# A change to a kernel

A Trainium2 kernel in raw Bass. Each change is traced through the code before it is run; then its result is given, and at the end why.

## The inputs

From the reference program:

~~~python
D_MODEL = 1024
BATCH = 1
SEQ = 512
DEPTH = 2
N_MIXERS = 2
HEAD_DIM = 64
ROPE_THETA = 10000.0
NORM_EPS = 1e-6
Q_BLOCK = 128
NSA_Q_HEADS = D_MODEL // HEAD_DIM
NSA_KV_HEADS = 4
NSA_GROUP = NSA_Q_HEADS // NSA_KV_HEADS
CMP_BLOCK = 32
CMP_STRIDE = 16
CMP_HIDDEN = 4 * HEAD_DIM
SEL_BLOCK = 64
SEL_TOPK = 8
SEL_Q_CHUNK = 32
NSA_WINDOW = 512
NSA_IN = NSA_Q_HEADS * HEAD_DIM + 6 * NSA_KV_HEADS * HEAD_DIM + 3 * NSA_Q_HEADS
SWA_Q_HEADS = D_MODEL // HEAD_DIM
SWA_KV_HEADS = 2
SWA_GROUP = SWA_Q_HEADS // SWA_KV_HEADS
SWA_WINDOW = 128
SWA_IN = SWA_Q_HEADS * HEAD_DIM + 2 * SWA_KV_HEADS * HEAD_DIM
MLP_HIDDEN = 4 * D_MODEL
DEPTH_2 = 1
N_MEM = 256
MIX_WIDTH = D_MODEL
POOL_WIDTH = MIX_WIDTH // 2
POOL_GROUPS = 4
POOL_GROUP_DIM = POOL_WIDTH // POOL_GROUPS
POOL_WINDOWS = (2, 4, 8, 16)
GLA_VALUE_WIDTH = MIX_WIDTH - POOL_WIDTH
GLA_KEY_WIDTH = GLA_VALUE_WIDTH // 2
GLA_HEADS = 4
GLA_DK = GLA_KEY_WIDTH // GLA_HEADS
GLA_DV = GLA_VALUE_WIDTH // GLA_HEADS
def setup_inputs(seed=0):
    out = dict(first_inputs(seed))
    for name, value in second_inputs(seed + 1).items():
        if name != "x":
            out[name + "_2"] = value
    return out
def setup_inputs(seed=0):
    import zlib
    import numpy as np
    out = dict(_drawn_inputs(seed))
    spreads = {}
    factors = {'nsa_phi_b1': 8.0,
     'nsa_phi_b2': 4.213,
     'swa_sinks': 4.701,
     'norm_mix_w_2': 2.809,
     'pool_scale_2': 6.114,
     'gk_b_2': 5.683,
     'gla_norm_w_2': 7.009,
     'norm_xattn_w_2': 8.0,
     'norm_mem_w_2': 8.0,
     'norm_ffn_w_2': 3.079,
     'ffn_conv_b_2': 26.8}
    for name, (base, spread) in spreads.items():
        noise = np.random.default_rng([zlib.crc32(name.encode()), seed]).standard_normal(out[name].shape)
        drawn = base * np.exp(spread * noise) if base else spread * noise
        out[name] = __import__('jax').numpy.asarray(drawn.astype(out[name].dtype))
    for name, factor in factors.items():
        out[name] = (out[name] * factor).astype(out[name].dtype)
    return out
~~~

## The kernel

This version passes the check below. Parts that the changes do not touch are left out, as marked.

~~~python
from contextlib import ExitStack
import concourse.bass as bass
import numpy as np
from concourse import mybir
F32 = mybir.dt.float32
F32R = mybir.dt.float32r
I32 = mybir.dt.int32
ALU = mybir.AluOpType
ACT = mybir.ActivationFunctionType
X = mybir.AxisListType.X
P = 128
D = 1024
S = 512
DC = D // P
SC = S // P
HD = 64
HEADS = D // HD
GROUPS = 4
NCMP = (S - 32) // 16 + 1
# ... lines 20 to 23 left out
RING = 4
# ... lines 25 to 33 left out
FF_GROUPS = (8, 8, 6)
# ... lines 35 to 39 left out
FIRST = {}
_n = 0
for _name, _count in STAGES:
    FIRST[_name] = _n
# ... lines 44 to 62 left out
def place_of_units():
    n = {name: FIRST[name] for name, _ in STAGES}
    of = list(range(UNITS))
# ... lines 66 to 72 stand in the diff
    stage("ffn", ((0, 16), (32, 8), (16, 16), (52, 8), (40, 12), (60, 8)))
    assert sorted(of) == list(range(UNITS))
    return of
PLACE = place_of_units()
class Plan:
    def __init__(self, name, before=None):
        self.name, self.nsa = name, name == "nsa"
        self.blocks, self.turns, self.copies = BLOCKS[name], TURNS[name], COPIES[name]
        self.works = [(g, kind, j) for g in range(GROUPS) for kind, j in ORDER[name]]
# ... lines 82 to 85 left out
        scores, exps, turned = (0, 0, 0) if before is None else before.ends
        copied = dict(act=0, dve=0) if before is None else dict(before.copied)
        self.t_bank = 3 if self.nsa else 4
        self.scored, self.expd, self.turn, self.copy = [], [], [], []
        self.s_free, self.t_free, self.nth = [], [], []
        last_s, last_t, n = {}, {}, self.nth0
        for w, (g, kind, j) in enumerate(self.works):
# ... lines 93 to 122 left out
        self.after, self.values = {}, []
        for w, (g, kind, j) in enumerate(self.works):
# ... lines 125 to 140 left out
        g, kind, j = self.works[w]
# ... lines 142 to 146 left out
    def work_of(self, g, kind, j):
        return self.works.index((g, kind, j))
# ... lines 149 to 156 left out
PLAN_NSA = Plan("nsa")
PLAN_SWA = Plan("swa", PLAN_NSA)
LAG = 2
ROTS = (8, 8, 4, 4, 4, 4, 8, 4, 4, 4, 4)
def rot_count(index):
    return 16 * sum(ROTS[i] for i in range(index % 2, index + 1, 2))
class Count:
    def __init__(self, sem, start=0):
        self.sem, self.base, self.turn, self.per, self.inner = sem, start, None, 0, 0
    def add(self, n=1):
# ... lines 167 to 190 left out
def build(nc, src, out):
    ctx = ExitStack()
    sb0 = (nc.sbuf_base + 63) // 64 * 64
    def at(name, kib, shape, dt=F32):
        return nc.alloc_sbuf_tensor_at(name, shape, dt, offset=sb0 + int(kib * KB))
    def sem(name):
        return ctx.enter_context(nc.semaphore(name))
    def scratch(name, shape):
        return nc.dram_tensor(name, shape, F32, kind="Internal").ap()
    ps = ctx.enter_context(nc.psum_tensor("ps", [P, 8, S], F32))
    x = at("x", 0, [P, DC, S])
    ah = at("ah", 16, [P, DC, S], F32R)
    al = at("al", 32, [P, DC, S], F32R)
    y = at("y", 48, [P, DC, S])
    raw = at("raw", 64, [P, RING, DC, P])
    wh = at("wh", 80, [P, RING, DC, P], F32R)
    wl = at("wl", 96, [P, RING, DC, P], F32R)
# ... lines 208 to 213 left out
    cond = at("cond", k1 + 0.375, [P, DC])
# ... lines 215 to 219 left out
    w0 = k1 + 2.5
    assert w0 + 68 <= 207.75, w0
    def small(name):
        a, b = COL[name]
        return sm[:, a:b]
    hh = at("hh", w0, [P, DC, S], F32R)
    hl = at("hl", w0 + 16, [P, DC, S], F32R)
    ada_mlp = at("ada_mlp", w0 + 32, [P, RING, 1024])
    acc_mlp = at("acc_mlp", w0 + 48, [P, 2, 1024])
    sqs = tt[:, 2]
# ... lines 230 to 243 stand in the diff
    kc_l = at("kc_l", w0 + 63, [P, 4, 32], F32R)
    vc_f = at("vc_f", w0 + 63.5, [P, 4, HD])
    gates = at("gates", w0 + 64.5, [P, SC, P])
# ... lines 247 to 291 left out
    xq = at("xq", w0 + 40, [P, DC, S])
# ... lines 293 to 299 left out
    lo_done = sem("lo_done")
    unit_used = sem("unit_used")
    evac = sem("evac")
# ... lines 303 to 309 left out
    adb_in = [sem(f"adb_in{i}") for i in range(2)]
    adb_used = sem("adb_used")
    adc_in = [sem(f"adc_in{i}") for i in range(RING)]
    adc_used = sem("adc_used")
    ada_sum = sem("ada_sum")
# ... lines 315 to 334 left out
    rot_kept = [sem(f"rot_kept{i}") for i in range(2)]
    kc_made = sem("kc_made")
    kc_kept = sem("kc_kept")
    vc_kept = sem("vc_kept")
# ... lines 339 to 344 stand in the diff
    comp_kept = sem("comp_kept")
    gate_made = sem("gate_made")
# ... lines 347 to 351 left out
    sc_made = sem("sc_made")
# ... lines 353 to 364 left out
    pv_made = sem("pv_made")
    o_high = sem("o_high")
    o_split = sem("o_split")
# ... lines 368 to 406 left out
    ROUND = 1.5 * 2 ** 23
    PI_IN = float(np.nextafter(np.float32(np.pi), np.float32(0)))
# ... lines 409 to 419 stand in the diff
    def small_at(name):
        return lambda c: small(name)[:, c:c + 1]
# ... lines 422 to 425 left out
    def pt_free(eng, plan, n):
        if n - plan.nth0 >= 4:
            eng.wait_ge(pv_made, plan.after_work(n - 4)[1])
        elif not plan.nsa:
            for index in (9, 10):
                eng.wait_ge(rot_kept[index % 2], rot_count(index))
# ... lines 432 to 434 left out
    def _(sp):
        sp.dma_start(sm[:], src["small"]).then_inc(small_in, 16)
        sp.dma_start(pos_i[:], src["pos"]).then_inc(small_in, 16)
        def units(a, b):
            for u in range(a, b):
                if u >= RING:
                    sp.wait_ge(lo_done, u - (RING - 1))
                sp.dma_start(raw[:, u % RING].rearrange("p k m -> p (k m)"), src["units"][PLACE[u]]).then_inc(raw_in[u % RING], 16)
        def load_q(plan, g, j):
            sp.dma_start(qs[:, j].bitcast(F32), qscr[4 * g + j]).then_inc(q_in[j], 16)
# ... lines 445 to 463 stand in the diff
            sp.dma_start(ada_in2[:, n % 2], src["ada"][16 + n]).then_inc(adb_in[n % 2], 16)
        def ada_load_mlp(n):
            if n >= RING:
                sp.wait_ge(adc_used, n - RING + 1)
            sp.dma_start(ada_mlp[:, n % RING], src["ada"][16 + ADA_NSA + n]).then_inc(adc_in[n % RING], 16)
        for n in range(16):
            if n >= RING:
                sp.wait_ge(ada_first, n - RING + 1)
            sp.dma_start(ada0[:, n % RING], src["ada"][n]).then_inc(ada_in[n % RING], 16)
            if n == RING - 1:
                sp.dma_start(x[:], src["xT"]).then_inc(x_in, 16)
        sp.wait_ge(trig_made, 2)
        sp.dma_start(trscr, ang[:, 4:6]).then_inc(trig_kept, 16)
        units(0, RING)
        sp.wait_ge(trig_kept, 16)
# ... lines 479 to 494 stand in the diff
        for j in range(4):
            load_q(PLAN_NSA, 0, j)
        load_k(PLAN_NSA, 0, 1)
        units(FIRST["nsa_out"], FIRST["nsa_out"] + RING)
        sp.wait_ge(comp_kept, 16 * 5)
        sp.wait_ge(vb_clear, 1)
# ... lines 501 to 514 stand in the diff
        sp.wait_ge(rot_kept[0], rot_count(6))
        load_k(PLAN_SWA, 0, 0)
        sp.wait_ge(rot_kept[1], rot_count(7))
# ... lines 518 to 526 stand in the diff
        units(FIRST["xq"] + RING, UNITS)
        for c in range(0, DC, 2):
            sp.wait_ge(out_ready, c + 2)
            sp.dma_start(out[:, c:c + 2], ah_f[:, c:c + 2]).then_inc(out_kept, 16)
        sp.wait_ge(out_kept, 16 * DC // 2)
    @block.gpsimd
    def _(pool):
        def low(u, slot):
            pool.wait_ge(hi_done, u + 1)
            nc.gpsimd.tensor_tensor(wl[:, slot], raw[:, slot], wh[:, slot].bitcast(F32), ALU.subtract).then_inc(lo_done, 1)
# ... lines 537 to 575 left out
    def _(pe):
        done = [0]
# ... lines 578 to 580 left out
        def products(out_ap, slot, high, low, k0=0, ks=DC, first=True, last=True, ready=None):
            for k in range(ks):
                if ready is not None:
                    pe.wait_ge(ready[0], ready[1] + k + 1)
                nc.tensor.matmul(out_ap, wh[:, slot, k], high[:, k0 + k], start=first and k == 0, stop=False)
                nc.tensor.matmul(out_ap, wl[:, slot, k], high[:, k0 + k], start=False, stop=False)
                mm = nc.tensor.matmul(out_ap, wh[:, slot, k], low[:, k0 + k], start=False, stop=last and k == ks - 1)
            return mm
        def products_t(bank, slot, high, low, tokens, ready=None):
# ... lines 590 to 599 left out
        def gemm(first, count, high, low, turned=False, tokens=S, ks=DC, ready=None):
            n0 = done[0] - first
            def one(u, slot):
                n = u + n0
                bank = (slot + n0) % RING
                bank_free(n)
                pe.wait_ge(lo_done, u + 1)
                if turned:
                    mm = products_t(bank, slot, high, low, tokens, ready)
                else:
                    mm = products(ps[:, bank, 0:tokens], slot, high, low, ks=ks, ready=ready)
                mm.then_inc(unit_used, 1)
            over_units(pe, first, first + count, one)
            done[0] += count
        def gemm_pairs(first, pairs, high, low, tokens=S):
            for u in range(first, first + 2 * pairs, 2):
                n, slot = done[0], u % RING
# ... lines 617 to 630 left out
        def quarters(bank, squares_of, start, stop, tokens=S):
# ... lines 632 to 635 left out
        def spread_out(bank, inverses, tokens=S):
            rows = tokens // 4
# ... lines 638 to 642 left out
        def root_spread(slot, tokens=S):
            pe.wait_ge(inv_made, squares[0])
            spread_out(4 + (squares[0] - 1) % 2, rs[:, slot], tokens).then_inc(spread, 1)
# ... lines 646 to 655 left out
                root_spread(1, tokens)
# ... lines 657 to 663 stand in the diff
            quarters(4 + q % 2, sqs, True, False)
            pe.wait_ge(sq_made, DC * (q + 1))
            quarters(4 + q % 2, sq[:, 1], False, True).then_inc(sq_used, DC)
            gemms_squared[0] += 1
            squares[0] += 1
            root_spread(slot)
        def ada(sums, rows):
            for m in range(8):
                mm = nc.tensor.matmul(sums[:, m:m + 1], rows[:, m * P:(m + 1) * P],
                                      small("ones")[:, 0:1], start=True, stop=True)
            mm.then_inc(ada_sum, 1)
        def attention(plan):
            pe.wait_ge(evac, done[0])
            works = plan.works
            def bank_read(of):
                if of is not None:
                    what, count = of
                    pe.wait_ge(cmp_read if what == "cmp" else p_made, count)
            def bank_copied(of):
                if of is not None:
                    engine, count = of
                    pe.wait_ge(copied(engine), count)
            def score(w):
# ... lines 687 to 701 left out
                slot = plan.k_slot(g, kind)
                pe.wait_ge(k_in[slot], plan.k_loads(g))
                for i, b, col in plan.blocks:
                    bank = plan.s_bank(w, b)
                    bank_read(plan.s_free[w][bank])
                    k0, k1 = plan.keys(i)
# ... lines 708 to 716 left out
                    mm.then_inc(sc_made, 1)
            def turn(w):
# ... lines 719 to 728 left out
                pe.wait_ge(p_scaled, n + 1)
# ... lines 730 to 735 stand in the diff
                            mm = nc.tensor.transpose(ps[:, plan.t_bank + b, col + c * P:col + (c + 1) * P],
                                                     pr[:, n % 3, at0:at0 + P], small("ident"))
                    mm.then_inc(p_turned, 1)
            def value(unit):
                g, kind, pair = unit
                bank = 6 + plan.pair_of(unit) % 2
                if kind == "cmp":
                    engine, count = plan.copy[plan.work_of(g, "cmp", 0)][2]
                    pe.wait_ge(copied(engine), count)
                    pe.wait_ge(vb_in, 64)
                    nc.tensor.matmul(ps[:, bank], vb[:, g, pair * P:(pair + 1) * P], ptc[:],
                                     start=False, stop=False).then_inc(pv_made, 1)
# ... lines 748 to 754 left out
                first = kind == 0
                if first and plan.pairs + plan.pair_of(unit) >= 2:
                    pe.wait_ge(o_split, plan.pairs + plan.pair_of(unit) - 1)
# ... lines 758 to 766 left out
                mm.then_inc(pv_made, 1)
            for t in range(len(works) + LAG + 1):
                if t < len(works):
                    score(t)
                if LAG <= t < len(works) + LAG:
# ... lines 772 to 784 stand in the diff
                    gemm(u + 4, 4, ah, al)
                elif b == 7:
                    gemm_squared(u, hh, hl, 0, ready=(hid_made, hid0 + 8 * grp), midway=sums)
# ... lines 788 to 794 left out
        for part in range(2):
            pe.wait_ge(ada_first, 8 * (part + 1))
# ... lines 797 to 827 stand in the diff
            for c in range(2):
# ... lines 829 to 837 stand in the diff
        gemm(FIRST["swa_in"], 2, ah, al, ready=(a_ready, A_READY["swa_in"]))
        gemm(FIRST["swa_in"] + 2, 1, ah, al, turned=True)
        gemm(FIRST["swa_in"] + 3, 8, ah, al)
# ... lines 841 to 846 left out
        gemm(u, 7, ah, al, ready=(a_ready, A_READY["mix_in"]))
        pe.wait_ge(evac, done[0] - 6)
# ... lines 849 to 869 left out
                mm = nc.tensor.transpose(ps[:, 4 + c, i * P:(i + 1) * P], ke[:, c, i * P:(i + 1) * P], small("ident"))
# ... lines 871 to 949 left out
        for what, grp in FFN_BLOCKS:
# ... lines 951 to 954 left out
            else:
                ready = (hid_made, 64 + sum(FF_GROUPS[:grp]))
# ... lines 957 to 962 left out
    def _(dve):
# ... lines 964 to 966 left out
        units = [0]
# ... lines 968 to 975 left out
        def rms(slot, tokens=S):
# ... lines 977 to 998 left out
        def norm(src_t, gain, shift, high, low, tokens=S, root=True):
# ... lines 1000 to 1021 left out
        def bank():
            b = banks[0] % RING
            banks[0] += 1
            units[0] += 1
            dve.wait_ge(unit_used, units[0])
            return ps[:, b]
# ... lines 1028 to 1033 left out
        def banks_loop(count, one, steps=0):
# ... lines 1035 to 1044 left out
        v.tensor_copy(ident_r[:], small("ident"))
# ... lines 1046 to 1050 left out
        for half in range(2):
# ... lines 1052 to 1059 left out
        def ada_read_out(part, sums):
            link(v.tensor_tensor(mod[:, part * 8:part * 8 + 8] if isinstance(part, int) else mod[:, bass.ds(part * 8, 8)],
                                 sums,
                                 small("ada_b")[:, bass.ds(part * 8, 8)], ALU.add))
        def ada_coef(layer, which):
            def m(p):
                return mod[:, 48 * layer + 8 * p:48 * layer + 8 * p + 8]
            def g(i):
                return small("norm_g")[:, 32 * layer + 8 * i:32 * layer + 8 * i + 8]
            gain, part = {0: (0, 1), 1: (None, 0), 2: (1, 2), 3: (2, 4), 4: (None, 3), 5: (3, 5)}[which]
            if gain is None:
                link(v.tensor_copy(coef[:, layer, which], m(part)))
            else:
                link(v.scalar_tensor_tensor(out=coef[:, layer, which], in0=m(part), scalar=1.0, in1=g(gain), op0=ALU.add,
                                            op1=ALU.mult))
# ... lines 1075 to 1090 left out
        for which in range(2):
            ada_coef(0, which)
        norm(x, coef_at(0, 0), coef_at(0, 1), ah, al, root=False)
        rots = [0]
        def rotary(to, whole=False, query=False):
# ... lines 1096 to 1106 left out
            v.tensor_tensor(to[:, 3], a, sin, ALU.mult).then_inc(evac, 1)
            v.tensor_tensor(to[:, 1], b, sin, ALU.mult)
            v.tensor_tensor(to[:, 2], b, cos, ALU.mult).then_inc(evac, 1)
            dve.wait_ge(evac, banks[0])
            v.tensor_tensor(to[:, 0], to[:, 0], to[:, 1], ALU.subtract)
            v.tensor_tensor(to[:, 2], to[:, 2], to[:, 3], ALU.add).then_inc(kc_made if whole else rot_sum, 1)
# ... lines 1113 to 1117 left out
            low, high = rot_low_of(index), rot_high_of(index).bitcast(F32)
            if query:
                op = v.scalar_tensor_tensor(out=low, in0=to[:, 0:4:2], scalar=HEAD_SCALE, in1=high,
                                            op0=ALU.mult, op1=ALU.subtract)
# ... lines 1122 to 1143 stand in the diff
                op = v.scalar_tensor_tensor(out=xb_l[kind][:, j].rearrange("p (g n) -> p g n", g=4),
                                            in0=x2[:, kind, :, 2 * j:2 * j + 16 * NCMP - 15:16],
                                            scalar=small("pe")[:, 16 * kind + j:16 * kind + j + 1],
                                            in1=xb_h[kind][:, j].bitcast(F32).rearrange("p (g n) -> p g n", g=4),
                                            op0=ALU.add, op1=ALU.subtract)
            op.then_inc(xb_made, 1)
        def attention(plan):
            works = plan.works
            def maxima(w, meanwhile):
                g, kind, j = works[w]
                if kind == "cmp":
                    meanwhile()
                    dve.wait_ge(sc_made, plan.scored[w][0])
                    if g:
                        dve.wait_ge(p_turned, plan.turn[plan.work_of(g - 1, "cmp", 0)][2])
# ... lines 1159 to 1165 left out
                for c, (i, b, col) in enumerate(plan.blocks):
                    dve.wait_ge(sc_made, plan.scored[w][plan.bank_end(c)])
                    k0, k1 = plan.keys(i)
# ... lines 1169 to 1178 left out
            def factor(w):
                g, kind, j = works[w]
                dve.wait_ge(p_made, plan.expd[w][-1])
                if kind == "cmp":
# ... lines 1183 to 1186 left out
                    v.tensor_tensor(st4[:, 3].rearrange("p (i h) -> p i h", i=SC),
                                    st4[:, 2].rearrange("p (i h) -> p i h", i=SC),
                                    gates[:, :, 12 * g:12 * g + 12:3], ALU.mult).then_inc(cmp_factor, 1)
# ... lines 1190 to 1194 left out
            def copy(w):
# ... lines 1196 to 1198 left out
                n = plan.nth[w]
                for b, (engine, cols) in enumerate(plan.copies):
# ... lines 1201 to 1206 stand in the diff
                c = plan.pair_of(unit)
                dve.wait_ge(o_high, plan.pairs + c + 1)
                v.tensor_tensor(al[:, c], ps[:, 6 + c % 2], ah[:, c].bitcast(F32), ALU.subtract).then_inc(o_split, 1)
            for t in range(len(works) + LAG + 3):
                def last():
# ... lines 1212 to 1215 left out
                else:
                    last()
                if LAG <= t < len(works) + LAG:
                    copy(t - LAG)
# ... lines 1220 to 1229 stand in the diff
                if c == 2:
                    dve.wait_ge(sq_used, DC * stds[0])
                    op = v.tensor_tensor(sqs, sq[:, 0], sq[:, 1], ALU.add)
                else:
                    dve.wait_ge(sq_added, 6 * summed[0] + c - 2)
                    op = v.tensor_tensor(sqs, sq[:, (c - 1) % 2], sqs, ALU.add)
                op.then_inc(sq_added, 1)
# ... lines 1237 to 1242 stand in the diff
                def up(c):
                    k = hid[0]
                    t = rs[:, k % 2]
                    v.tensor_scalar(t, bank(), 0.0, None, ALU.max).then_inc(evac, 1)
                    dve.wait_ge(evac, banks[0])
# ... lines 1248 to 1251 left out
                def down(c):
                    if grp == 0:
# ... lines 1254 to 1275 stand in the diff
                        for which in range(5):
                            ada_coef(1, which)
                    squared_out(lambda c: v.tensor_tensor(y[:, c], bank(), y[:, c], ALU.add))
                    continue
# ... lines 1280 to 1313 stand in the diff
        v.tensor_scalar(kc_f[0:HD, :, 0:NCMP], ps[0:HD, 4, 0:4 * NCMP].rearrange("p (g n) -> p g n", g=4),
                        small("b2k")[0:HD], None, ALU.add)
        for g in range(GROUPS):
# ... lines 1317 to 1319 left out
        v.tensor_tensor(kc_l[:], kc_f[:], kc_h[:].bitcast(F32), ALU.subtract).then_inc(comp_ready, 1)
        dve.wait_ge(gate_made, 1)
# ... lines 1322 to 1341 stand in the diff
        for _ in range(4):
            rotary(pair_s, query=True)
        attention(PLAN_SWA)
# ... lines 1345 to 1350 left out
        def out_bank(o, rows=P, cols=S, scale=None):
            b = bank()[0:rows, 0:cols]
            (v.tensor_copy(o, b) if scale is None else v.tensor_scalar(o, b, scale, None, ALU.mult)).then_inc(evac, 1)
# ... lines 1354 to 1388 left out
        def values(c):
# ... lines 1390 to 1500 left out
        for what, grp in FFN_BLOCKS:
# ... lines 1502 to 1539 left out
    def _(act):
# ... lines 1541 to 1546 left out
        one = small("ones")[:, 0:1]
# ... lines 1548 to 1550 left out
        def highs(first, last):
            def high(u, slot):
                act.wait_ge(raw_in[slot], (u // RING + 1) * 16 if isinstance(u, int) else (u - slot) * 4 + 16)
                if not isinstance(u, int) or u >= RING:
                    act.wait_ge(unit_used, u - (RING - 1))
                a.copy(wh[:, slot], raw[:, slot]).then_inc(hi_done, 1)
            over_units(act, first, min(last, UNITS), high)
# ... lines 1558 to 1572 left out
        def root(slot, tokens=S):
            act.wait_ge(sq_used, squared[0])
            rows = tokens // 4
# ... lines 1576 to 1578 left out
        def highs_of_norm(high, shift=None, tokens=S):
# ... lines 1580 to 1598 left out
        def rotated(index, made_of, grp=None, branch=0):
            r = index % 2
            act.wait_ge(rot_sum, index + 1)
            if index >= 2:
                act.wait_ge(rot_kept[r], rot_count(index - 2))
            a.activation(rot_high_of(index), made_of[:, 0:4:2], ACT.Copy,
                         scale=1.0 if grp is None else HEAD_SCALE).then_inc(rot_high, 1)
            act.wait_ge(rot_made, index + 1)
            for low_part, rot in enumerate((rot_high_of(index), rot_low_of(index))):
                for half in range(2):
                    src_ap = rot[:, half].bitcast(F32)
                    if grp is not None:
                        row = 64 * low_part + 32 * half
                        act.dma_start(qscr[4 * grp:4 * grp + 4, row:row + 32], src_ap).then_inc(rot_kept[r], 16)
                        continue
                    for twice in range(2):
                        row = 64 * twice + 32 * half
                        act.dma_start(kscr[branch, :, low_part, row:row + 32], src_ap).then_inc(rot_kept[r], 16)
        def token_highs(kind):
            act.wait_ge(x2_in[kind], 32)
            if kind:
                act.wait_ge(x2_in[0], 32)
                act.wait_ge(xb_made, 1)
            for j in range(16):
                op = a.activation(xb_h[kind][:, j].rearrange("p (g n) -> p g n", g=4),
                                  x2[:, kind, :, 2 * j:2 * j + 16 * NCMP - 15:16], ACT.Identity,
                                  bias=small("pe")[:, 16 * kind + j:16 * kind + j + 1])
            op.then_inc(xb_high, 1)
        highs(4, 6)
        act.wait_ge(kc_made, 1)
        for half in range(2):
            act.dma_start(cscr[0, :, 32 * half:32 * half + 32], pair[:, 2 * half]).then_inc(kc_kept, 16)
        highs(6, 8)
        for n in range(2):
            act.wait_ge(evac, 2 + n + 1)
            act.dma_start(cscr[1, 2 * n:2 * n + 2], vtmp[:, n]).then_inc(vc_kept, 16)
# ... lines 1635 to 1652 stand in the diff
                act.dma_start(kcscr[:, part, 64 * twice:64 * twice + 64].rearrange("g d n -> d g n"),
                              tile[0:HD].bitcast(F32)).then_inc(comp_kept, 16)
        act.dma_start(vcscr.rearrange("g n d -> n g d"), vc_f[0:32]).then_inc(comp_kept, 16)
        def attention(plan):
            works = plan.works
            def exponentials(w):
# ... lines 1659 to 1668 left out
                for c, (i, b, col) in enumerate(plan.blocks):
                    act.wait_ge(nm_made, 4 * n + (plan.bank_end(c) + 1 if plan.nsa else 4))
                    k0, k1 = plan.keys(i)
# ... lines 1672 to 1691 left out
            def high(unit):
# ... lines 1693 to 1703 left out
        def mlp(name, b0, hid0):
            u = FIRST[name]
            hid = hid0
            for b, (what, grp) in enumerate(MLP_BLOCKS):
# ... lines 1708 to 1713 left out
                elif b < 7:
                    highs(u + RING, u + DC + RING)
                else:
                    highs_and_squares(u, y, b0 + UNITS_MLP - DC)
# ... lines 1718 to 1724 stand in the diff
        squares(x, (x_new, 0))
# ... lines 1726 to 1822 left out
        for what, grp in FFN_BLOCKS:
# ... lines 1824 to 1841 left out
def unit_tiles(w, order=None):
    rows, cols = w.shape
# ... lines 1844 to 1862 left out
    units = [flat(unit_tiles(np.concatenate([halves(kc, 4), vc, halves(q, HEADS), halves(ks, 4), halves(kw, 4),
                                             vs, vw, g], axis=1)))]
    for kind in range(2):
# ... lines 1866 to 1870 left out
    units.append(flat(unit_tiles(np.concatenate([halves(q, HEADS), halves(k4, 4), v], axis=1))))
# ... lines 1872 to 1886 left out
    units = np.concatenate(units)
# ... lines 1888 to 1901 left out
        b1=by_chunk(i["nsa_phi_b1"][0]), b2k=np.pad(i["nsa_phi_b2"][0, 0][:, None], ((0, HD), (0, 0))),
# ... lines 1903 to 1914 left out
    ada = i["ada_w"].reshape(2, DC, P, 6, D).transpose(0, 3, 1, 2, 4).reshape(96, P, D)
    xt = i["x"][0].T.reshape(DC, P, S).transpose(1, 0, 2)
    mem = i["mem_2"][0].T.reshape(DC, P, MEM).transpose(1, 0, 2)
    return dict(units=units, small=table, ada=ada, xT=xt, memT=mem,
                pos=np.broadcast_to(i["positions"], (P, S)))
# ... lines 1920 to 1934 left out
~~~

## The check

Each version is built for the chip and then run in the instruction-level simulator with its race detector on. The run must end, and the outputs must be finite and agree with the reference within bounds. A version can fail by a data race, a semaphore race, a deadlock, NaN or inf, wrong values, a read of memory that it has not written, or a refusal by the build. The simulator fills memory that was never written with NaN and refuses most reads of bytes that still belong to an earlier tile. The race detector takes semaphore waits and drains, with what follows from them, as order. Queue order serves between TensorE's matmuls and transposes, except in the row-tile case below; on another engine it does not order a compute instruction's write after an earlier compute instruction's read, whatever the distance. It also counts as data races, when nothing orders them, two engines on one PSUM bank and 32-partition quadrant, reads included; two matmuls from different row tiles of one tiling mode into one bank and quadrant; and two Pool instructions in which different Q7 cores both read or both write the same 16 partitions, the cores being counted from each operand's start partition. A wait on an engine's compute instruction covers its earlier compute instructions. Most reads of SBUF or PSUM bytes last written under another tensor's name are refused, padding included.

## Change 1, to the kernel above

~~~diff
--- before.py
+++ after.py
@@ -66,7 +66,8 @@
     def stage(name, runs):
         got = [n[name] + a + k for a, count in runs for k in range(count)]
         of[n[name]:n[name] + len(got)] = got
-    stage("nsa_in", ((0, 4), (12, 4), (16, 4), (20, 1), (4, 8)))
+    stage("nsa_in", [(0, 4), (12, 4), (16, 4), (4, 8)] + [(21 + 4 * kind + u, 1) for kind in range(2) for u in (0, 2, 1, 3)]
+          + [(20, 1)])
     stage("swa_in", ((8, 2), (10, 1), (0, 8)))
     for name in ("mlp0", "mlp1"):
         stage(name, [(8 * b, 8) for b in (0, 2, 1, 4, 3, 6, 5, 7)])
@@ -230,14 +231,15 @@
     ada0 = at("ada0", w0, [P, RING, 1024])
     acc0 = at("acc0", w0 + 64, [P, 1024])
     pair = at("pair", w0, [P, 4, S])
-    acc_in = at("acc_in", w0 + 36, [P, 1024])
+    acc_in = at("acc_in", 112, [P, 1024])
     rot_h = at("rot_h", w0 + 12, [P, 2, 2, S], F32R)
     rot_l = at("rot_l", w0 + 20, [P, 2, 2, S], F32R)
     vv = at("vv", w0 + 28, [P, 2, SC, 4 * HD])
     vtmp = at("vtmp", 48, [P, 2, S])
     ada_in2 = at("ada_in2", 116, [P, 2, 1024])
     xb_h = [at(f"xb_h{i}", (w0 + 44, 48)[i], [P, 16, 4 * NCMP], F32R) for i in range(2)]
-    xb_l = [at(f"xb_l{i}", (w0 + 52, w0)[i], [P, 16, 4 * NCMP], F32R) for i in range(2)]
+    xb_l = [at(f"xb_l{i}", (w0 + 52, w0 + 36)[i], [P, 16, 4 * NCMP], F32R) for i in range(2)]
+    hp = at("hp", 60, [P, 2, 2 * P])
     h1 = at("h1", w0 + 60, [P, 2, 2, 4 * NCMP])
     kc_f = at("kc_f", w0 + 62, [P, 4, 32])
     kc_h = at("kc_h", w0 + 62.5, [P, 4, 32], F32R)
@@ -339,6 +341,8 @@
     x2_in = [sem(f"x2_in{i}") for i in range(2)]
     xb_high = sem("xb_high")
     xb_made = sem("xb_made")
+    phi_turned = sem("phi_turned")
+    h1_sum = sem("h1_sum")
     h1_made = sem("h1_made")
     comp_made = sem("comp_made")
     comp_ready = sem("comp_ready")
@@ -409,11 +413,13 @@
     def kv_place(n, pair):
         return (2, 3, 6, 7)[2 * (n % 2) + n // 4], n // 2 % 2 * 256 + pair * P
     A_READY = {k: DC * i for i, k in enumerate(("nsa_in", "mlp0", "swa_in", "mlp1", "mix_in", "xq", "mem", "ffn"))}
-    BANKS_MIX_OUT = FIRST["xq"] - 4
+    BANKS_MIX_OUT = FIRST["xq"] - 6
     FFN_BLOCKS = (("up", 0), ("down", 0), ("up", 1), ("down", 1), ("up", 2), ("down", 2))
     HEAD_SCALE = HD ** -0.5
     MLP_BLOCKS = (("up", 0), ("down", 0), ("up", 1), ("down", 1), ("up", 2), ("down", 2), ("up", 3), ("down", 3))
-    ADA_NSA, ADA_MLP = 24, 56
+    ADA_NSA, ADA_MLP = 16, 64
+    ADA_WORKS = {**{w: w for w in range(8)}, **{w + 6: w for w in range(8, 16)}}
+    ADA_TURNS = {9: 0, 24: 1}
     block = ctx.enter_context(nc.Block())
     def coef_at(layer, which):
         return lambda c: coef[:, layer, which, c:c + 1]
@@ -445,19 +451,21 @@
         def load_k(plan, g, branch):
             to = plan.k_slot(g, branch)
             sp.dma_start(ks[:, to].bitcast(F32), kscr[branch, g].rearrange("h p t -> p h t")).then_inc(k_in[to], 16)
-        def next_loads(plan, g):
-            branches = (0, 1) if plan.nsa else (0,)
-            for pair in range(2):
-                for j in (2 * pair, 2 * pair + 1):
-                    sp.wait_ge(sc_made, plan.scored[plan.work_of(g, branches[-1], j)][-1])
+        def loads_during(plan):
+            for w, (g, kind, j) in enumerate(plan.works):
+                if g + 1 < GROUPS and (kind == 1 or not plan.nsa):
+                    sp.wait_ge(sc_made, plan.scored[w][-1])
+                    if not plan.nsa and j == 0:
+                        sp.wait_ge(rot_kept[(8 + g) % 2], rot_count(8 + g))
+                        load_k(plan, g + 1, 0)
                     load_q(plan, g + 1, j)
-                    if not plan.nsa and j == 0:
-                        load_k(plan, g + 1, 0)
-                    if plan.nsa and j == 1:
-                        sp.wait_ge(sc_made, plan.scored[plan.work_of(g, 0, 3)][-1])
-                        load_k(plan, g + 1, 0)
-            if plan.nsa:
-                load_k(plan, g + 1, 1)
+                    if plan.nsa and j == 3:
+                        load_k(plan, g + 1, 1)
+                elif g + 1 < GROUPS and (kind, j) == (0, 3):
+                    sp.wait_ge(sc_made, plan.scored[w][-1])
+                    load_k(plan, g + 1, 0)
+                if plan.nsa and w in ADA_WORKS and ADA_WORKS[w] + 2 < ADA_NSA:
+                    ada_load_in(ADA_WORKS[w] + 2)
         def ada_load_in(n):
             if n >= 2:
                 sp.wait_ge(adb_used, n - 1)
@@ -479,16 +487,17 @@
         sp.wait_ge(t_made, DC)
         sp.dma_start(trig[:], trscr).then_inc(trig_in, 16)
         units(RING, 8)
-        sp.wait_ge(kc_kept, 32)
-        sp.wait_ge(vc_kept, 32)
-        for kind in range(2):
+        def load_tokens(kind):
             for half in range(2):
                 sp.dma_start(x2[64 * half:64 * half + 64, kind, :, 0:S - half],
                              cscr[kind].rearrange("g d t -> d g t")[:, :, half:S]).then_inc(x2_in[kind], 16)
-        for n in range(ADA_NSA):
-            if 8 + n < FIRST["nsa_out"]:
-                units(8 + n, 9 + n)
-            ada_load_in(n)
+        units(8, 9)
+        sp.wait_ge(vc_kept, 32)
+        load_tokens(1)
+        units(9, 10)
+        sp.wait_ge(kc_kept, 32)
+        load_tokens(0)
+        units(10, FIRST["nsa_out"])
         for index in (4, 5):
             sp.wait_ge(rot_kept[index % 2], rot_count(index))
         load_k(PLAN_NSA, 0, 0)
@@ -501,14 +510,15 @@
         sp.dma_start(kcs[:].bitcast(F32), kcscr.rearrange("g h p n -> p g h n")).then_inc(kcs_in, 16)
         for j in range(4):
             sp.dma_start(vb[32 * j:32 * j + 32, :, HD * j:HD * j + HD], vcscr.rearrange("g n d -> n g d")).then_inc(vb_in, 16)
-        for g in range(GROUPS - 1):
-            next_loads(PLAN_NSA, g)
-        units(FIRST["nsa_out"] + RING, FIRST["mlp0"] + RING)
+        for n in range(2):
+            ada_load_in(n)
+        loads_during(PLAN_NSA)
+        sp.wait_ge(pv_made, len(PLAN_NSA.values))
         for n in range(ADA_MLP):
             ada_load_mlp(n)
-            u = FIRST["mlp0"] + RING + n
+            u = FIRST["nsa_out"] + RING + n
             units(u, u + 1)
-        units(FIRST["mlp0"] + RING + ADA_MLP, FIRST["swa_in"] + RING)
+        units(FIRST["nsa_out"] + RING + ADA_MLP, FIRST["swa_in"] + RING)
         sp.wait_ge(t_made, 3 * DC)
         sp.dma_start(trig[:], trscr).then_inc(trig_in, 16)
         units(FIRST["swa_in"] + RING, FIRST["swa_out"])
@@ -518,9 +528,7 @@
         for j in range(4):
             load_q(PLAN_SWA, 0, j)
         units(FIRST["swa_out"], FIRST["swa_out"] + RING)
-        for g in range(GROUPS - 1):
-            sp.wait_ge(rot_kept[(8 + g) % 2], rot_count(8 + g))
-            next_loads(PLAN_SWA, g)
+        loads_during(PLAN_SWA)
         units(FIRST["swa_out"] + RING, FIRST["xq"] + RING)
         sp.wait_ge(evac, BANKS_MIX_OUT)
         sp.dma_start(me[:], src["memT"]).then_inc(x_in, 16)
@@ -657,7 +665,7 @@
         def gemm_squared(first, high, low, slot, ready=None, ks=DC, midway=None):
             for c in range(DC):
                 gemm(first + c, 1, high, low, ready=ready, ks=ks)
-                if c == 3 and midway:
+                if c == DC - 2 and midway:
                     midway()
             q = squares[0]
             pe.wait_ge(sq_added, 6 * (gemms_squared[0] + 1))
@@ -730,6 +738,9 @@
                 place = {i: b * S + col for i, b, col in plan.blocks}
                 for b, parts in enumerate(plan.turns):
                     bank_copied(plan.t_free[w][b])
+                    if plan.nsa and b == 2 and w in ADA_TURNS:
+                        pe.wait_ge(adb_used, 8 * (ADA_TURNS[w] + 1))
+                        ada(ps[:, plan.t_bank + b, 256:264], acc_in)
                     for kb, col in parts:
                         for c, i in enumerate(plan.queries(kb)):
                             at0 = place[i] + (kb - plan.keys(i)[0]) * P
@@ -772,13 +783,15 @@
                     turn(t - LAG)
                 for unit in plan.after.get(t - LAG, ()):
                     value(unit)
+        def ada_late(k):
+            pe.wait_ge(adc_used, 8 * (k + 1))
+            ada(ps[:, 6, 8 * k:8 * k + 8], acc_mlp[:, k % 2])
         def mlp(name, hid0):
             u = FIRST[name]
             for b, (what, grp) in enumerate(MLP_BLOCKS):
                 def sums():
                     if name == "mlp0" and b:
-                        pe.wait_ge(adc_used, 8 * b)
-                        ada(ps[:, 6, 8 * b:8 * b + 8], acc_mlp[:, (b - 1) % 2])
+                        ada_late(b)
                 if what == "up":
                     gemm(u, 4, ah, al, ready=(a_ready, A_READY[name]))
                     sums()
@@ -797,31 +810,37 @@
             ada(ps[:, 6 + part, 0:8], acc0)
             if part == 0:
                 root_spread(1)
-        def ada_in_sum(k):
-            pe.wait_ge(adb_used, 8 * (k + 1))
-            ada(ps[:, 7, 8 * k:8 * k + 8], acc_in)
         u = FIRST["nsa_in"]
         gemm(u, RING, ah, al, ready=(a_ready, 0))
         gemm(u + RING, 4, ah, al)
         gemm_pairs(u + 8, 2, ah, al)
-        ada_in_sum(0)
-        gemm(u + 12, 1, ah, al, turned=True)
-        gemm(u + 13, 8, ah, al)
-        for m in range(4):
+        gemm(u + 12, 8, ah, al)
+        for kind in range(2):
             n = done[0]
             bank_free(n)
+            pe.wait_ge(xb_made, kind + 1)
+            rows = 4 * NCMP
+            o = ps[0:rows, n % RING, 0:2 * P].rearrange("p (a f) -> p a f", a=2)
             for half in range(2):
-                v = FIRST["phi"] + 2 * m + half
-                pe.wait_ge(lo_done, v + 1)
-                if half == 0:
-                    pe.wait_ge(xb_made, m // 2 + 1)
-                products(ps[:, n % RING, 0:4 * NCMP], v % RING, xb_h[m // 2], xb_l[m // 2], k0=8 * half,
-                         first=half == 0, last=half == 1).then_inc(unit_used, 1)
+                v = u + 20 + 4 * kind + 2 * half
+                slot = v % RING
+                pe.wait_ge(lo_done, v + 2)
+                for k in range(DC):
+                    high, low = xb_h[kind][:, DC * half + k], xb_l[kind][:, DC * half + k]
+                    nc.tensor.matmul(o, high, wh[:, slot:slot + 2, k], start=half == 0 and k == 0, stop=False)
+                    nc.tensor.matmul(o, high, wl[:, slot:slot + 2, k], start=False, stop=False)
+                    mm = nc.tensor.matmul(o, low, wh[:, slot:slot + 2, k], start=False, stop=half == 1 and k == DC - 1)
+                mm.then_inc(unit_used, 2)
             done[0] += 1
-            if m == 0:
-                ada_in_sum(1)
+        gemm(u + 28, 1, ah, al, turned=True)
+        for kind in range(2):
+            pe.wait_ge(evac, done[0] - 2 + kind)
+            for m in range(2):
+                mm = nc.tensor.transpose(ps[:, 4 + kind, 4 * NCMP * m:4 * NCMP * (m + 1)],
+                                         hp[0:4 * NCMP, kind, m * P:(m + 1) * P], small("ident")[0:4 * NCMP, 0:4 * NCMP])
+            mm.then_inc(phi_turned, 1)
         w2 = small("w2").rearrange("p (k c d) -> p k c d", k=2, c=2)
-        pe.wait_ge(h1_made, 4)
+        pe.wait_ge(h1_made, 2)
         for c in range(2):
             mm = nc.tensor.matmul(ps[0:HD, 4, 0:4 * NCMP], w2[:, 0, c], h1[:, 0, c], start=c == 0, stop=c == 1)
         for g in range(GROUPS):
@@ -829,9 +848,8 @@
                 mm = nc.tensor.matmul(ps[0:NCMP, 5, g * HD:(g + 1) * HD], h1[:, 1, c, g * NCMP:(g + 1) * NCMP],
                                       w2[:, 1, c], start=c == 0, stop=c == 1)
         mm.then_inc(comp_made, 1)
-        ada_in_sum(2)
         attention(PLAN_NSA)
-        gemm_squared(FIRST["nsa_out"], ah, al, 0, ready=(o_split, 0))
+        gemm_squared(FIRST["nsa_out"], ah, al, 0, ready=(o_split, 0), midway=lambda: ada_late(0))
         square_sums()
         mlp("mlp0", 0)
         square_sums()
@@ -1122,22 +1140,16 @@
             else:
                 op = v.tensor_tensor(low, to[:, 0:4:2], high, ALU.subtract)
             op.then_inc(rot_made, 1)
-        adas = [0]
-        def ada_in_steps(count):
-            for n in range(adas[0], adas[0] + count):
-                if n and n % 8 == 0:
-                    dve.wait_ge(ada_sum, 2 + n // 8)
-                    ada_read_out(1 + n // 8, ps[:, 7, n - 8:n])
-                dve.wait_ge(adb_in[n % 2], 16 * (n // 2 + 1))
-                w = ada_in2[:, n % 2]
-                if n % 8 == 0:
-                    op = v.tensor_scalar(acc_in[:], w, cond[:, 0:1], None, ALU.mult)
-                else:
-                    dve.wait_ge(adb_used, n)
-                    op = v.scalar_tensor_tensor(out=acc_in[:], in0=w, scalar=cond[:, n % 8:n % 8 + 1], in1=acc_in[:],
-                                                op0=ALU.mult, op1=ALU.add)
-                op.then_inc(adb_used, 1)
-            adas[0] += count
+        def ada_in_step(n):
+            dve.wait_ge(adb_in[n % 2], 16 * (n // 2 + 1))
+            w = ada_in2[:, n % 2]
+            if n % 8 == 0:
+                op = v.tensor_scalar(acc_in[:], w, cond[:, 0:1], None, ALU.mult)
+            else:
+                dve.wait_ge(adb_used, n)
+                op = v.scalar_tensor_tensor(out=acc_in[:], in0=w, scalar=cond[:, n % 8:n % 8 + 1], in1=acc_in[:],
+                                            op0=ALU.mult, op1=ALU.add)
+            op.then_inc(adb_used, 1)
         def token_blocks(kind):
             dve.wait_ge(xb_high, kind + 1)
             for j in range(16):
@@ -1201,6 +1213,9 @@
                     if engine != "dve":
                         continue
                     dve.wait_ge(p_turned, plan.turn[w][b])
+                    if plan.nsa and b == 2 and w in ADA_TURNS:
+                        dve.wait_ge(ada_sum, 3 + ADA_TURNS[w])
+                        ada_read_out(2 + ADA_TURNS[w], ps[:, plan.t_bank + b, 256:264])
                     pt_free(dve, plan, n)
                     v.tensor_copy(pt[:, n % 4, b * S:b * S + cols], ps[:, plan.t_bank + b, 0:cols]).then_inc(pt_dve, 1)
             def split(unit):
@@ -1220,10 +1235,14 @@
                 for unit in plan.after.get(t - LAG - 2, ()):
                     if plan.is_last(unit):
                         split(unit)
+                if plan.nsa and t in ADA_WORKS:
+                    ada_in_step(ADA_WORKS[t])
         summed = [0]
-        def squared_out(one):
+        def squared_out(one, meanwhile=None):
             for c in range(DC):
                 one(c).then_inc(evac, 1)
+                if meanwhile:
+                    meanwhile(c)
                 if c < 2:
                     continue
                 dve.wait_ge(sq_made, DC * stds[0] + c)
@@ -1237,6 +1256,19 @@
             summed[0] += 1
         def copy_out():
             squared_out(lambda c: v.tensor_copy(y[:, c], bank()))
+        def ada_step(n):
+            dve.wait_ge(adc_in[n % RING], 16 * (n // RING + 1))
+            w, a = ada_mlp[:, n % RING], acc_mlp[:, n // 8 % 2]
+            if n % 8 == 0:
+                op = v.tensor_scalar(a, w, cond[:, 0:1], None, ALU.mult)
+            else:
+                dve.wait_ge(adc_used, n)
+                op = v.scalar_tensor_tensor(out=a, in0=w, scalar=cond[:, n % 8:n % 8 + 1], in1=a,
+                                            op0=ALU.mult, op1=ALU.add)
+            op.then_inc(adc_used, 1)
+        def ada_take(k):
+            dve.wait_ge(ada_sum, 5 + k)
+            ada_read_out(4 + k, ps[:, 6, 8 * k:8 * k + 8])
         def mlp(layer):
             hid = [32 * layer]
             for b, (what, grp) in enumerate(MLP_BLOCKS):
@@ -1254,22 +1286,6 @@
                         v.tensor_copy(y[:, c], bank()).then_inc(evac, 1)
                     else:
                         v.tensor_tensor(y[:, c], bank(), y[:, c], ALU.add).then_inc(evac, 1)
-                def ada_step(n):
-                    k = n // 8
-                    if n % 8 == 5 and k:
-                        dve.wait_ge(ada_sum, 5 + k)
-                        ada_read_out(4 + k, ps[:, 6, 8 * k:8 * k + 8])
-                    if n >= ADA_MLP:
-                        return
-                    dve.wait_ge(adc_in[n % RING], 16 * (n // RING + 1))
-                    w, a = ada_mlp[:, n % RING], acc_mlp[:, k % 2]
-                    if n % 8 == 0:
-                        op = v.tensor_scalar(a, w, cond[:, 0:1], None, ALU.mult)
-                    else:
-                        dve.wait_ge(adc_used, n)
-                        op = v.scalar_tensor_tensor(out=a, in0=w, scalar=cond[:, n % 8:n % 8 + 1], in1=a,
-                                                    op0=ALU.mult, op1=ALU.add)
-                    op.then_inc(adc_used, 1)
                 if b == 7:
                     if layer == 0:
                         ada_coef(0, 5)
@@ -1280,34 +1296,36 @@
                 for c in range(DC):
                     (up if what == "up" else down)(c)
                     if layer == 0:
-                        ada_step(8 * b + c)
+                        ada_step(8 * (b + 1) + c)
+                        if c == 5 and b:
+                            ada_take(b)
         dve.wait_ge(trig_in, 16)
         rotary(pair, whole=True)
         for n in range(2):
             v.tensor_copy(vtmp[:, n], bank()).then_inc(evac, 1)
-        ada_in_steps(2)
         for _ in range(2):
             rotary(pair)
-            ada_in_steps(1)
         for branch in range(2):
             for half, b in enumerate(pair_banks()):
                 op = v.tensor_copy(vv[:, branch, 2 * half:2 * half + 2], b.rearrange("p (i f) -> p i f", i=2))
                 op.then_inc(evac, 1)
-            ada_in_steps(2)
-        v.tensor_copy(gates[:].rearrange("p i f -> p (i f)"), bank()).then_inc(evac, 1)
         for n in range(4):
             rotary(pair, query=True)
-            ada_in_steps(2)
-            if n % 2:
-                token_blocks(n // 2)
-        for m in range(4):
+            if n < 2:
+                token_blocks(n)
+        for kind in range(2):
             n = banks[0]
             banks[0] += 1
-            units[0] += 2
+            units[0] += 4
             dve.wait_ge(unit_used, units[0])
-            v.tensor_scalar(h1[:, m // 2, m % 2], ps[:, n % RING, 0:4 * NCMP], small("b1")[:, m:m + 1], None,
-                            ALU.add).then_inc(evac, 1)
-            ada_in_steps(2)
+            v.tensor_copy(hp[0:4 * NCMP, kind], ps[0:4 * NCMP, n % RING, 0:2 * P]).then_inc(evac, 1)
+        v.tensor_copy(gates[:].rearrange("p i f -> p (i f)"), bank()).then_inc(evac, 1)
+        for kind in range(2):
+            dve.wait_ge(phi_turned, kind + 1)
+            for m in range(2):
+                op = v.tensor_scalar(h1[:, kind, m], ps[:, 4 + kind, 4 * NCMP * m:4 * NCMP * (m + 1)],
+                                     small("b1")[:, 2 * kind + m:2 * kind + m + 1], None, ALU.add)
+            op.then_inc(h1_sum, 1)
         v.memset(kc_f[:], 0.0)
         link(v.memset(vc_f[:], 0.0))
         dve.wait_ge(comp_made, 1)
@@ -1322,20 +1340,19 @@
         for index in (4, 5):
             dve.wait_ge(rot_kept[index % 2], rot_count(index))
         v.memset(vb[:], 0.0).then_inc(vb_clear, 1)
-        dve.wait_ge(ada_sum, 5)
-        ada_read_out(4, ps[:, 7, 16:24])
         attention(PLAN_NSA)
-        for which in range(2, 5):
-            ada_coef(0, which)
-        copy_out()
+        ada_coef(0, 2)
+        ada_coef(0, 4)
+        squared_out(lambda c: v.tensor_copy(y[:, c], bank()), lambda c: [ada_step(n) for n in (2 * c, 2 * c + 1) if n < 8])
+        ada_take(0)
+        ada_coef(0, 3)
         add_y(0, 2)
         norm(x, coef_at(0, 3), coef_at(0, 4), ah, al)
         mlp(0)
         add_y(0, 5)
         norm(x, coef_at(1, 0), coef_at(1, 1), ah, al)
         dve.wait_ge(trig_in, 32)
-        dve.wait_ge(ada_sum, 12)
-        ada_read_out(11, ps[:, 6, 56:64])
+        ada_take(7)
         ada_coef(1, 5)
         rotary(pair_s)
         v.tensor_copy(vv[:, 0, :, 0:P], bank().rearrange("p (i f) -> p i f", i=SC)).then_inc(evac, 1)
@@ -1635,18 +1652,18 @@
         for branch in range(2):
             highs(8 + 2 * branch, 10 + 2 * branch)
             rotated(branch, pair, branch=branch)
-        highs(12, 17)
-        act.wait_ge(evac, 13)
+        highs(12, 16)
+        for n in range(4):
+            highs(16 + 2 * n, 18 + 2 * n)
+            rotated(2 + n, pair, grp=n)
+            if n < 2:
+                token_highs(n)
+        highs(24, 33)
+        act.wait_ge(evac, 23)
         a.activation(gates[:], gates[:], ACT.Sigmoid).then_inc(gate_made, 1)
-        for n in range(4):
-            highs(17 + 2 * n, 19 + 2 * n)
-            rotated(2 + n, pair, grp=n)
-            if n % 2:
-                token_highs(n // 2)
-        for m in range(4):
-            highs(25 + 2 * m, 27 + 2 * m)
-            act.wait_ge(evac, 22 + m)
-            a.activation(h1[:, m // 2, m % 2], h1[:, m // 2, m % 2], ACT.Gelu_apprx_tanh).then_inc(h1_made, 1)
+        for kind in range(2):
+            act.wait_ge(h1_sum, kind + 1)
+            a.activation(h1[:, kind], h1[:, kind], ACT.Gelu_apprx_tanh).then_inc(h1_made, 1)
         act.wait_ge(comp_ready, 1)
         for part, tile in enumerate((kc_h, kc_l)):
             for twice in range(2):
@@ -1718,7 +1735,7 @@
                 u += DC
         attention(PLAN_NSA)
         u = FIRST["nsa_out"]
-        n = 25
+        n = 23
         highs_and_squares(u, y, n)
         n += 8
         root(0)
~~~

### Trace

1. Hunks in order.
   - `stage("nsa_in")` now spans the phi units, with gates last.
   - `acc_in` goes to 112, `xb_l[1]` to w0+36; `hp` is new at 60.
   - `phi_turned`, `h1_sum` are new. `BANKS_MIX_OUT` becomes -6, `ADA_NSA` 16, `ADA_MLP` 64; `ADA_WORKS`, `ADA_TURNS` are new.
   - SP: `loads_during`, token loads, ada loads moved.
   - PE: midway at c=6, ada inside `turn`, `ada_late`, phi with swapped operands, transposes to banks 4 and 5.
   - DVE: ada steps inside attention and nsa_out, new evacuations. ACT: new order and counts.

2. Unit order. The new list has 4+4+4+8+8+1 = 29 entries: places 0-3, 12-19, 4-11, then 21,23,22,24, 25,27,26,28, then 20. That is a permutation. The old phi unit was `2 * m + half`, so the new units 20 and 21 hold both output chunks of half 0, and 22 and 23 those of half 1. Slots `v % RING` are 0 and 2, so `slot:slot+2` never wraps.

3. Phi product. The stationary `xb_h[kind][:, 8*half+k]` is [128,124] F32R, the moving operand is [128,2,128] F32R, and the output is 124 rows by 256 fp32, within 2 KiB. Start is true only at half 0, k 0. `wait_ge(lo_done, v + 2)` covers both units. Each half adds 2 to `unit_used`: 20 → 22 → 24 for kind 0, → 28 for kind 1, then 29 for gates. DVE adds 4 per kind, so it waits for 24, 28 and 29. These agree.

4. Bank counts. 8 banks, 4 for pairs and 8 for queries give 20; phi makes 22 and gates 23. ACT waits `evac` 23 for gates. PE waits `done[0] - 2 + kind` = 21, 22, which are the two `hp` copies. `n = 23` follows for nsa_out. 31 fewer-bank arithmetic is not needed: phi took 8 units in 4 banks and now takes 2, so -4 becomes -6.

5. Does `hp` at 60..62 KiB overwrite live bytes? It lies in the `y` range; the place of `x2` is left out, but xb_h[1] at 48 with its `xb_made` wait suggests that `x2` may be there. The last DVE reads of `x2[:, 1]` are in `token_blocks(1)`, after `xb_high` 2, so ACT's reads are over. Queue order does not cover DVE's own write after read, but rotaries n=2 and n=3 run between and contain `dve.wait_ge(evac, banks[0])` on later DVE instructions. That covers it. `xb_h[1]` on 48..55.75 ends below 60.

6. Token loads. SP waits `vc_kept` 32 before loading kind 1 and `kc_kept` 32 before kind 0, so vtmp at 48..52 has been stored before either load. ACT issues those stores after `highs(6, 8)`, which needs only units up to 7, loaded already. No cycle arises.

7. ACT progress. High 24 needs `unit_used` 21, given by kind 0 half 0, which needs `lo_done` 22. High 28 needs 25, given by kind 1 half 0 with `lo_done` 26. High 32 needs 29, the gates unit. Raws 29-32 come after `rot_kept` of indices 4 and 5, whose DMAs ACT issues before `highs(24, 33)`. The chain advances.

8. `xb_l[1]` at w0+36..43.75 ends before `xb_h[0]` at w0+44 and starts where `vv` ends. It no longer shares bytes with `pair`, still in use by rotaries n=2 and 3.

9. Transposes. `hp[0:124, kind, 128 cols]` with a 124×124 identity gives [128,124]. Bank 4 serves kind 0, bank 5 kind 1, so DVE's read of bank 4 does not meet PE's write of bank 5. The w2 matmuls reuse both banks after `h1_made` 2, which follows `h1_sum` 2 and thus DVE's reads. The PSUM page of the Trainium skill asks for guarding by bank and quadrant; these waits do that.

10. Ada in attention. Steps 0..7 run at t=0..7. PE turns w=9 at t=11 and waits `adb_used` 8. DVE's copy(9) waits `ada_sum` 3 before step 8 overwrites `acc_in` at t=14. Steps 8..15 end at t=21, and turn 24 is at t=26 with `ada_sum` 4. Does `start=True` damage the bank? The ada matmuls come after `bank_copied` and before that work's transposes, which are complete writes, so no open sum is lost. The read is before the `pt_dve` increment that frees the bank. Whether bank index 2 uses only 256 columns, is a DVE copy, and whether w=9 and 24 are not "cmp" rests on ORDER and COPIES, left out; the printed lines show no contradiction.

11. SP side. `ada_load_in(step + 2)` waits `adb_used` step+1, reached at DVE t equal to w. Loads needed for g+1 are issued at works of g, and DVE's step 7 needs nothing of a later group. Steps 0 and 1 are loaded after `vb_clear`, which precedes DVE's attention. No deadlock.

12. `acc_in` at 112..116 and `ada_in2` at 116..124 are live during attention. The owners of 112 onward are left out; their first new write follows all nsa_in rotaries, and the trig table is reloaded before SWA.

13. MLP ada. `ada_mlp` at w0+32..48 overlays `vv`; SP now waits all `pv_made`. Steps 0..7 run at c=0..3 of nsa_out, so `adc_used` 8 is met before PE's midway at c=6. `ada_late(0)` writes bank 6 after the products waited on `o_split`. Load n=12 waits step 8, at mlp block 0, c=0, whose unit nsa_out+8 came at n=4. Last: step 63 at b=6, c=7, then `ada_late(7)` waits 64.

14. Bank 6 reuse: `ada_take(b)` stands after step 8(b+1)+5, and `ada_late(b+1)` waits all of that group, so the read is over. Group b+1's accumulator slot was read by late(b-1), taken already. Sums run 5..12, and parts 2,3 then 4..11 fill `mod`; coefs 2 and 4 use parts 2 and 3, coef 3 uses part 4 after `ada_take(0)`.

15. `loads_during(PLAN_SWA)` waits `rot_kept` at j=0 before that group's first load, if j=0 leads the order; the other waits match the old ones.

16. Every countable line agrees. The riskiest new access is the ada sum in the turn bank at columns 256:264, closed by `ada_sum` 3 and 4 in `copy`. Some doubt stays over the left-out layout and work order; a pass is forecast.

Verdict before the run: it passes the check (chance of passing: 72 in 100).

### Result

The version passed the check. It also gave the right result on a Trainium2 chip.

## Why change 1 passed

A near version deadlocked:

~~~text
DeadlockException: Deadlock detected!
simulate(): machine quiescent with 50 timeline(s) still parked — deadlock:
  core 0 I-1091: parked on SemWait { wait: SyncWait { sync_type: semaphore, id: 180, ant_name: Some("cmp_factor"), wait_mode: sem_ge_imm, wait_value: Some(1), wait_reg: None }, receive_overhead_ns: 35 }
  core 0 I-13538: parked on SemWait { wait: SyncWait { sync_type: semaphore, id: 118, ant_name: Some("adb_in0"), wait_mode: sem_ge_imm, wait_value: Some(32), wait_reg: None }, receive_overhead_ns: 11 }
[cut]
~~~

From that version to this one (the hunks that bear on the fault; one other is left out):

~~~diff
--- before.py
+++ after.py
@@ -452,17 +452,19 @@
             to = plan.k_slot(g, branch)
             sp.dma_start(ks[:, to].bitcast(F32), kscr[branch, g].rearrange("h p t -> p h t")).then_inc(k_in[to], 16)
-        def next_loads(plan, g):
-            branches = (0, 1) if plan.nsa else (0,)
-            for pair in range(2):
-                for j in (2 * pair, 2 * pair + 1):
-                    sp.wait_ge(sc_made, plan.scored[plan.work_of(g, branches[-1], j)][-1])
+        def loads_during(plan):
+            for w, (g, kind, j) in enumerate(plan.works):
+                if g + 1 < GROUPS and (kind == 1 or not plan.nsa):
+                    sp.wait_ge(sc_made, plan.scored[w][-1])
+                    if not plan.nsa and j == 0:
+                        sp.wait_ge(rot_kept[(8 + g) % 2], rot_count(8 + g))
+                        load_k(plan, g + 1, 0)
                     load_q(plan, g + 1, j)
-                    if not plan.nsa and j == 0:
-                        load_k(plan, g + 1, 0)
-                    if plan.nsa and j == 1:
-                        sp.wait_ge(sc_made, plan.scored[plan.work_of(g, 0, 3)][-1])
-                        load_k(plan, g + 1, 0)
-            if plan.nsa:
-                load_k(plan, g + 1, 1)
+                    if plan.nsa and j == 3:
+                        load_k(plan, g + 1, 1)
+                elif g + 1 < GROUPS and (kind, j) == (0, 3):
+                    sp.wait_ge(sc_made, plan.scored[w][-1])
+                    load_k(plan, g + 1, 0)
+                if plan.nsa and w in ADA_WORKS and ADA_WORKS[w] + 2 < ADA_NSA:
+                    ada_load_in(ADA_WORKS[w] + 2)
         def ada_load_in(n):
             if n >= 2:
@@ -511,8 +513,5 @@
         for n in range(2):
             ada_load_in(n)
-        for g in range(GROUPS - 1):
-            next_loads(PLAN_NSA, g)
-            for n in range(2 + 5 * g, min(7 + 5 * g, ADA_NSA)):
-                ada_load_in(n)
+        loads_during(PLAN_NSA)
         sp.wait_ge(pv_made, len(PLAN_NSA.values))
         for n in range(ADA_MLP):
~~~

The easiest break is the loop between SP and DVE inside attention. DVE runs `ada_in_step(ADA_WORKS[t])` in program order. Step 2, at t=2, waits for `adb_in[0]` at 16 * (2 // 2 + 1) = 32.

In the near version SP issued load 2 only after `next_loads(PLAN_NSA, 0)`. That call waits for `sc_made` of group 0's kind-1 works up to j=3. Later scores need banks freed through ACT and DVE, and DVE was itself stopped at step 2. The message shows I-13538 parked on `adb_in0` at 32, exactly that step. The wait on `cmp_factor` at 1 is likely downstream, since DVE makes that increment in `factor`.

Here `loads_during` walks the works and calls `ada_load_in(ADA_WORKS[w] + 2)` at each work that `ADA_WORKS` names, while a load is left. After w=0 it issues load 2, which waits for `adb_used` 1, given by step 0 at t=0. Load 15 follows w=19 and waits for `adb_used` 14, given by step 13 at t=19; step 15 runs at t=21. SP's score waits up to w concern works at least two before the t of the step that uses the load (eight for loads 8 and 9).

The deciding rule comes from the code: each engine's stream is in order, so a producer must not wait for work behind its consumer. The message confirms it.

The trace in hindsight. The forecast was right. Step 11 decided it: `ada_load_in(step + 2)` waits for `adb_used` step+1, reached by DVE at t equal to w. It left unsaid that SP's `sc_made` wait at w is no later than scores DVE passes before the ada step at t = w + 2 or later that uses the load, and step 16 named the turn bank as the riskiest access instead. Steps 5, 10, 12 and 15 rested on left-out lines: the place of `x2`, ORDER and COPIES, the owners at 112, and the order of j. The pass settles those doubts for the simulator, and the chip gave the right result.

To carry over. When chunked loads are consumed at fixed steps of another engine's loop, run both streams for the first steps and check that every wait ahead of a load can be met before the step that needs it.
